# A change to a kernel

A Trainium2 kernel in Tile. Each change is traced through the code before it is run; then its result is given, and at the end why.

## The inputs

From the reference program:

~~~python
D_MODEL = 1024
BATCH = 1
SEQ = 256
DEPTH = 2
CHUNK = 64
Q_BLOCK = 128
N_MIXERS = 2
EPS = 1e-6
MLA_HEADS = 16
MLA_NOPE = 64
MLA_ROPE = 32
MLA_V = 64
MLA_Q_LORA = 384
MLA_KV_LORA = 256
MLA_IN = MLA_Q_LORA + MLA_KV_LORA + MLA_ROPE
ROPE_THETA = 10000.0
SSM_EXPAND = 2
D_INNER = SSM_EXPAND * D_MODEL
SSM_HEADDIM = 64
SSM_HEADS = D_INNER // SSM_HEADDIM
SSM_GROUPS = 4
SSM_HPG = SSM_HEADS // SSM_GROUPS
SSM_STATE = 128
SSM_CONV = 4
SSM_CHUNK = CHUNK
CONV_DIM = D_INNER + 2 * SSM_GROUPS * SSM_STATE
SSM_IN = D_INNER + CONV_DIM + SSM_HEADS
D_FF = 2816
N_EXPERTS = 8
TOP_K = 2
D_EXPERT = 2816
kernel_name = "hybrid_mla_mamba2_moe_adaln_stream"
~~~

The reference program's inputs, by name, type and shape:

~~~text
x: float32 [1, 256, 1024]
c: float32 [1, 1024]
positions: int32 [1, 256]
ada_w: float32 [2, 1024, 6144]
ada_b: float32 [2, 6144]
norm_g: float32 [2, 2, 1024]
mla_w_in: float32 [1, 1024, 672]
mla_q_norm: float32 [1, 384]
mla_kv_norm: float32 [1, 256]
mla_w_uq: float32 [1, 384, 1536]
mla_w_ukv: float32 [1, 256, 2048]
mla_w_out: float32 [1, 1024, 1024]
ssm_w_in: float32 [1, 1024, 5152]
ssm_conv_w: float32 [1, 4, 3072]
ssm_conv_b: float32 [1, 3072]
ssm_dt_bias: float32 [1, 32]
ssm_a_log: float32 [1, 32]
ssm_d: float32 [1, 32]
ssm_norm: float32 [1, 2048]
ssm_w_out: float32 [1, 2048, 1024]
ffn_w_gate: float32 [1, 1024, 2816]
ffn_w_up: float32 [1, 1024, 2816]
ffn_w_down: float32 [1, 2816, 1024]
moe_w_router: float32 [1, 1024, 8]
moe_w_gate: float32 [1, 8, 1024, 2816]
moe_w_up: float32 [1, 8, 1024, 2816]
moe_w_down: float32 [1, 8, 2816, 1024]
final_norm: float32 [1024]
~~~

## The kernel

This version passes the check below. Parts that the changes do not touch are left out, as marked.

~~~python
import math
from contextlib import ExitStack
import numpy as np
import concourse.bass as bass
import concourse.tile as tile
from concourse import mybir
from concourse.bass import ds
from concourse._compat import with_exitstack
F32 = mybir.dt.float32
F32R = mybir.dt.float32r
I32 = mybir.dt.int32
U32 = mybir.dt.uint32
AF = mybir.ActivationFunctionType
ALU = mybir.AluOpType
AX = mybir.AxisListType
PSUM = bass.MemoryType.PSUM
P = 128
S = 256
D = 1024
DC = D // P
EPS = 1e-6
NH, NOPE, ROPE, VD = 16, 64, 32, 64
QL, KVL = 384, 256
DFF = 2816
DI = 2048
SH, SHD, SG, SN = 32, 64, 4, 128
HPG = SH // SG
NE = 8
# ... lines 29 to 31 left out
C_ID, C_V, C_U, C_IOTA, C_FREQ, C_SIGN = 0, 128, 256, 384, 512, 513
NCONST = 514
# ... lines 34 to 45 left out
def rows(ap, n, off=0):
    return bass.AP(tensor=ap.tensor, offset=ap.offset + off, ap=[[P, n], [1, P]])
def bcast(ap, n, off=0, parts=P):
    return bass.AP(tensor=ap.tensor, offset=ap.offset + off, ap=[[0, parts], [1, n]])
@with_exitstack
def body(ctx: ExitStack, tc, x, c, positions, ada_w, ada_b, norm_g,
# ... lines 52 to 57 left out
    V, A, PE, G, SP = nc.vector, nc.scalar, nc.tensor, nc.gpsimd, nc.sync
    def mark(name, ap):
        if dbg is not None and name in dbg:
            SP.dma_start(dbg[name], ap)
# ... lines 62 to 81 stand in the diff
    def load(ap, k):
        n = ap.shape[1]
        t = raw(k * n).rearrange("p (k n) -> p k n", k=k)
        SP.dma_start(t, ap.rearrange("(k p) n -> p k n", p=P))
        return t
    def load8(ap):
        return [load(ap[h * 512:(h + 1) * 512, :], 4) for h in range(2)]
    def hilo(n):
        hi = hlp.tile([P, 1024], F32R, tag="whi", name="whi")
        lo = hlp.tile([P, 1024], F32R, tag="wlo", name="wlo")
        return hi[:, :n], lo[:, :n]
    def split(hi, lo, src):
        A.copy(hi, src)
        V.tensor_sub(lo, src, hi)
    def parts(w):
        k, n = w.shape[1], w.shape[2]
        step = min(k, 1024 // n)
        res = []
        for k0 in range(0, k, step):
            hi, lo = hilo(step * n)
            hi = hi.rearrange("p (k n) -> p k n", k=step)
            lo = lo.rearrange("p (k n) -> p k n", k=step)
            split(hi, lo, w[:, k0:k0 + step, :])
            res += [(hi[:, i, :], lo[:, i, :]) for i in range(step)]
        return res
    def unit8(w, c0, n):
# ... lines 108 to 149 stand in the diff
            V.scalar_tensor_tensor(acc, w[k // 4][:, k % 4, :], cond[:, k:k + 1], acc, op0=ALU.mult, op1=ALU.add)
        if keep is not None:
            return
        ps = pt()
        for m in range(4):
            PE.matmul(ps[:, m:m + 1], acc[:, m * P:(m + 1) * P], ones[:, 0:1], start=True, stop=True)
        V.tensor_add(mod[:, i, 4 * u:4 * u + 4], ps[:, :4], vecT[:, 0, 48 * i + 4 * u:48 * i + 4 * u + 4])
    gsc = pd.tile([P, 2, 2, DC], F32, name="gsc")
    def make_gsc(i, t):
        sc = mod[:, i, 24 * t + 8:24 * t + 16]
        g = vecT[:, 0, 96 + 16 * i + 8 * t:96 + 16 * i + 8 * t + 8]
        V.scalar_tensor_tensor(gsc[:, i, t, :], sc, 1.0, g, op0=ALU.add, op1=ALU.mult)
    hT_hi = pd.tile([P, DC, S], F32R, name="hT_hi")
    hT_lo = pd.tile([P, DC, S], F32R, name="hT_lo")
    def rstd_of(src, nch, scale):
        ps = pt()
        for k in range(nch):
            sq = nrm.tile([P, S], F32, tag="sq", name="sq")
            A.activation(sq, src(k), AF.Square)
            PE.matmul(ps[:, :S], ones, sq, start=(k == 0), stop=(k == nch - 1))
        r = nrm.tile([P, S], F32, tag="rstd", name="rstd")
# ... lines 171 to 215 stand in the diff
        V.tensor_scalar(kk, kk, MAGIC, None, op0=ALU.add)
        V.tensor_scalar(kk, kk, MAGIC, None, op0=ALU.subtract)
        pieces, rest = [], 2 * math.pi
        for bits in (5, 17, 26, None):
# ... lines 220 to 228 left out
        A.activation(ct, kk, AF.Sin, bias=halfpi, scale=-1.0)
        mark("ct", ct)
        mark("st", st)
        qT = mp.tile([98, NH, S], F32, name="qT")
        kT = mp.tile([98, NH, S], F32, name="kT")
# ... lines 234 to 236 left out
        G.memset(qT[96:97, :, 0:64], 1.0)
        G.memset(kT[96:98], 0.0)
        G.memset(kT[96:98, :, 192:256], NEG)
        G.memset(kT[96:97, :, 192:256], 0.0)
# ... lines 241 to 279 stand in the diff
            for k in range(n):
                g = vecT[:, 2, g0 + k:g0 + k + 1]
# ... lines 282 to 319 stand in the diff
        for part in range(2):
            ws = []
            for k in range(2):
                hi, lo = hilo(1024)
                split(hi.rearrange("p (h n) -> p h n", h=NH), lo.rearrange("p (h n) -> p h n", h=NH),
                      wh[k][:, :, part * 64:part * 64 + 64])
# ... lines 326 to 332 stand in the diff
                    V.tensor_copy(kT[0:64, 2 * t + 1, :], ps[64:128, :S])
# ... lines 334 to 358 stand in the diff
                V.reduce_max(mx[:, 0:1], sc[:, 0:128], axis=AX.X)
                V.reduce_max(mx[:, 1:2], sc[:, 128:384], axis=AX.X)
                V.tensor_scalar(mx, mx, -ATT_SCALE, None, op0=ALU.mult)
                pe = mw.tile([P, 384], F32, tag="pe", name="pe", bufs=3)
# ... lines 363 to 374 left out
                A.copy(pT, tp[:, :384])
                r0 = h2 * 64
                vs = slice(h * 64, h * 64 + 64)
                PE.matmul(ops[r0:r0 + 64, 0:128], v_sb[:, 0, vs], pT[:, 0:128], start=True, stop=True)
# ... lines 379 to 404 stand in the diff
            wg = load8(ffn_w_gate[0, :, s * 512:s * 512 + n])
            wu = load8(ffn_w_up[0, :, s * 512:s * 512 + n])
# ... lines 407 to 424 stand in the diff
        def ffn_down(s, ahi, alo, nch):
            last = s == nsl - 1
            for u in range(nch // 2):
                r0 = s * 512 + u * 256
                ws = parts(load(ffn_w_down[0, r0:r0 + 256, :], 2))
                for m in range(DC):
                    sl = slice(m * 128, (m + 1) * 128)
                    for k in range(2):
                        kk = 2 * u + k
                        mm3(yps[m // 2][:, (m % 2) * S:(m % 2 + 1) * S],
# ... lines 435 to 451 stand in the diff
        for k in range(DC):
            resid(yps[k // 2][:, (k % 2) * S:(k % 2 + 1) * S], k, 0, 1)
    mark("x2", xT)
    if stop == "ffn":
        return
    with ExitStack() as lctx:
# ... lines 458 to 469 left out
        dcol = sp1.tile([P, 16], F32, name="dcol")
# ... lines 471 to 476 left out
        V.tensor_copy(vr, cst[:, C_V:C_V + P])
        onesr = sp1.tile([P, P], F32R, name="onesr")
        V.tensor_copy(onesr, ones)
        umask = cst[:, C_U:C_U + P]
# ... lines 481 to 489 stand in the diff
        z = sp2.tile([32, S], F32, name="z")
        w = sp2.tile([32, S], F32, name="w")
        q = sp2.tile([32, S], F32, name="q")
        V.tensor_scalar(xb, ps[:32, :S], hcol[:, 0:1], None, op0=ALU.add)
        V.scalar_tensor_tensor(e, xb, -1.0, xb, op0=ALU.mult, op1=ALU.max)
        A.activation(e, e, AF.Exp, scale=-1.0)
        V.tensor_scalar(z, e, 2.0, None, op0=ALU.add)
# ... lines 497 to 502 left out
        V.scalar_tensor_tensor(q, q, 1.0, z, op0=ALU.add, op1=ALU.mult)
        V.tensor_scalar(xb, xb, 0.0, None, op0=ALU.max)
# ... lines 505 to 513 left out
        da_lo = sp1.tile([P, 2, SH], F32R, name="da_lo")
        split(da_hi, da_lo, dt_tok[:, :, 32:64])
        tail = sp1.tile([P, SH], F32, name="tail")
        tp = pt()
# ... lines 518 to 532 stand in the diff
            A.activation(t, ps, AF.Identity, bias=vecT[:, 1, 96 + ch:97 + ch], scale=cw(3))
            for j in range(1, 4):
                V.scalar_tensor_tensor(t[:, j:], ps[:, :S - j], cw(3 - j), t[:, j:],
                                       op0=ALU.mult, op1=ALU.add)
# ... lines 537 to 544 stand in the diff
        cb1 = sp1.tile([P, SG, P], F32, name="cb1")
        for g in range(SG):
            ps = pt()
            PE.matmul(ps[:, 0:256], bT[:, g, 0:128], cmT[:, g, :], start=True, stop=True)
            PE.matmul(ps[:, 256:384], bT[:, g, 128:256], cmT[:, g, 128:256], start=True, stop=True)
            V.tensor_mul(cb0[:, g, 0:128], ps[:, 0:128], umask)
            A.copy(cb0[:, g, 128:256], ps[:, 128:256])
# ... lines 552 to 562 stand in the diff
                for t in range(4):
                    PE.transpose(ps[:, t * P:(t + 1) * P], xg[:, t, j * P:(j + 1) * P], ident)
                V.tensor_tensor(xdt[:, j, :].rearrange("p (h d) -> p h d", h=HPG),
# ... lines 566 to 572 stand in the diff
            for q in range(2):
                h0 = HPG * g + 4 * q
                for j in range(2):
                    rs = []
# ... lines 577 to 587 left out
                    if j == 1:
                        ps = pt()
                        PE.matmul(ps, onesr, rs[0], start=True, stop=False)
                        PE.matmul(ps, onesr, rs[1], start=False, stop=True)
                        for i in range(4):
                            A.activation(m0[:, 4 * q + i, 128:256], ps[:, i * P:(i + 1) * P], AF.Exp,
                                         bias=tail[:, h0 + i:h0 + i + 1])
# ... lines 595 to 614 stand in the diff
            for t in range(4):
# ... lines 616 to 639 stand in the diff
    if stop == "ssm":
        return
    ep = scoped(ctx, "moe", 1, "left")
    rctx = dctx.enter_context(ExitStack())
    er = scoped(rctx, "router")
    x_tok = ep.tile([P, 2, D], F32, name="x_tok")
    wrt = er.tile([P, DC, NE], F32, name="wrt")
    SP.dma_start(wrt, moe_w_router[0].rearrange("(k p) n -> p k n", p=P))
# ... lines 648 to 684 stand in the diff
    V.tensor_copy(lgT, ps[:NE, :S])
    lg = er.tile([P, 2, NE], F32, name="lg")
    ps = pt()
    for j in range(2):
# ... lines 689 to 694 stand in the diff
    wts = er.tile([P, 2, 4], F32, name="wts")
    m12 = er.tile([P, 2, 2, NE], F32, name="m12")
    sel = ep.tile([P, 2, NE], F32, name="sel")
    gates = ep.tile([P, 2, NE], F32, name="gates")
# ... lines 699 to 718 left out
    ps = pt()
    PE.matmul(ps[:, 0:NE], umask, sel[:, 0, :], start=True, stop=True)
    PE.matmul(ps[:, NE:2 * NE], umask, sel[:, 1, :], start=True, stop=False)
    PE.matmul(ps[:, NE:2 * NE], ones, sel[:, 0, :], start=False, stop=True)
# ... lines 723 to 738 stand in the diff
    def gather(sel2, n):
        hi = ew.tile([P, 2, DC, P], F32R, tag="xe_hi", name="xe_hi")
        lo = ew.tile([P, 2, DC, P], F32R, tag="xe_lo", name="xe_lo")
        for cc in range(DC):
# ... lines 743 to 751 left out
    class Expert:
# ... lines 753 to 756 left out
        def prep(self):
# ... lines 758 to 762 left out
            A.copy(self.pT, ps[:, :S])
            self.gs = ew.tile([P, 1], F32, tag="gs", name="gs")
            self.gcol(self.gs, ps[:, S:S + 2 * NE].rearrange("p (z e) -> p z e", z=2))
# ... lines 766 to 772 stand in the diff
                for k in range(2):
                    kk = 2 * u + k
                    self.acc3(banks, n, self.xhi[:, kk, :], self.xlo[:, kk, :], *ws[k],
# ... lines 776 to 778 left out
        def acc3(banks, n, ahi, alo, whi, wlo, first, last):
            for a, w, f, l in ((ahi, whi, first, False), (ahi, wlo, False, False), (alo, whi, False, last)):
                for b in range((n + 511) // 512):
                    m = min(512, n - 512 * b)
                    PE.matmul(banks[b][:, :m], a, w[:, b * 512:b * 512 + m], start=f, stop=l)
        def silu(self, s):
            n = SL[s][1]
            self.sg = ew.tile([P, 1024], F32, tag="sg", name="sg")
# ... lines 787 to 789 left out
        def mul(self, s):
            n = SL[s][1]
            for b, bank in enumerate(self.acc["u", s]):
                m = min(512, n - 512 * b)
                sl = slice(b * 512, b * 512 + m)
                V.tensor_mul(self.sg[:, sl], self.sg[:, sl], bank[:, :m])
# ... lines 796 to 821 stand in the diff
            yhi = ew.tile([P, D], F32R, tag="yhi", name="yhi", bufs=1)
            ylo = ew.tile([P, D], F32R, tag="ylo", name="ylo", bufs=1)
            for nh in range(2):
                sl = slice(nh * 512, (nh + 1) * 512)
# ... lines 826 to 834 left out
    prev = None
    psel = None
    for e in range(NE):
        if e % 2 == 0:
            psel = ew.tile([P, 2, 2, P], F32R, tag="psel", name="psel")
# ... lines 840 to 845 stand in the diff
                    xe[0][:, i], xe[1][:, i])
        ex.stream("g", 0)
        ex.silu(0)
# ... lines 849 to 868 left out
        prev = ex
# ... lines 870 to 876 left out
        V.tensor_scalar(pos2, pos, float(P), None, op0=ALU.subtract)
# ... lines 878 to 911 left out
        ot = ew.tile([P, D], F32, tag="sg", name="ot")
# ... lines 913 to 923 left out
def kernel(**inputs):
# ... lines 925 to 929 left out
    for name, a in given:
        arrays[f"in_{name}_dram"] = a
        args.append(nc.dram_tensor(f"in_{name}_dram", a.shape, mybir.dt.from_np(a.dtype),
                                   kind="ExternalInput").ap())
    args.append(nc.dram_tensor("out_0_dram", (1, S, D), F32, kind="ExternalOutput").ap())
# ... lines 935 to 938 left out
~~~

## The check

Each version is built for the chip and then run in the instruction-level simulator with its race detector on. The run must end, and the outputs must be finite and agree with the reference within bounds. A version can fail by a data race, a semaphore race, a deadlock, NaN or inf, wrong values, a read of memory that it has not written, or a refusal by the build. The simulator fills memory that was never written with NaN and refuses most reads of bytes that still belong to an earlier tile. Tile gives a tile its slot at its first write; tiles of one tag take their slots in the order in which the code first writes them, while other ready work may be reordered; a deadlock over slots is found when the kernel is built.

## Change 1, to the kernel above

~~~diff
--- before.py
+++ after.py
@@ -62,20 +62,16 @@
     per = ctx.enter_context(tc.tile_pool(name="per", bufs=1, side="left"))
     rawp = ctx.enter_context(tc.tile_pool(name="rawp", bufs=8, side="left"))
     hlp = ctx.enter_context(tc.tile_pool(name="hlp", bufs=4, side="left"))
+    xctx = ctx.enter_context(ExitStack())
+    px = xctx.enter_context(tc.tile_pool(name="px", bufs=1, side="right"))
     dctx = ctx.enter_context(ExitStack())
     pd = dctx.enter_context(tc.tile_pool(name="pd", bufs=1, side="right"))
     nrm = dctx.enter_context(tc.tile_pool(name="nrm", bufs=2, side="right"))
     def scoped(ectx, name, bufs=1, side="right"):
         return ectx.enter_context(tc.tile_pool(name=name, bufs=bufs, side=side, reuse_waits="tile"))
-    psA = ctx.enter_context(tc.tile_pool(name="psA", bufs=4, space=PSUM))
-    psB = ctx.enter_context(tc.tile_pool(name="psB", bufs=2, space=PSUM))
-    psT = ctx.enter_context(tc.tile_pool(name="psT", bufs=2, space=PSUM))
-    def pa():
-        return psA.tile([P, 512], F32, tag="pa", name="pa")
-    def pb():
-        return psB.tile([P, 512], F32, tag="pb", name="pb")
+    psum = ctx.enter_context(tc.tile_pool(name="psum", bufs=8, space=PSUM))
     def pt():
-        return psT.tile([P, 512], F32, tag="pt", name="pt")
+        return psum.tile([P, 512], F32, tag="pt", name="pt")
     def raw(n):
         t = rawp.tile([P, 2048], F32, tag="raw", name="raw")
         return t[:, :n]
@@ -108,42 +104,30 @@
         return parts(w[0][:, :, c0:c0 + n]) + parts(w[1][:, :, c0:c0 + n])
     def cols(ws, sl):
         return [(hi[:, sl], lo[:, sl]) for hi, lo in ws]
-    cst = per.tile([P, NCONST], F32, name="cst")
-    SP.dma_start(cst, consts)
-    xctx = ExitStack()
-    x_in = scoped(xctx, "xin").tile([P, 2, D], F32, name="x_in")
-    SP.dma_start(x_in, x[0].rearrange("(j p) d -> p j d", p=P))
     cT = pd.tile([P, DC], F32, name="cT")
     SP.dma_start(cT, c.rearrange("o (k p) -> p (o k)", p=P))
-    vecs = pd.tile([P, 3, P], F32, name="vecs")
-    SP.dma_start(vecs[0:96, 0, :], rows(ada_b, 96))
-    SP.dma_start(vecs[96:128, 0, :], rows(norm_g, 32))
-    ident = cst[:, C_ID:C_ID + P]
+    cond = pd.tile([P, DC], F32, name="cond")
+    A.activation(cond, cT, AF.Silu)
     ones = per.tile([P, P], F32, name="ones")
+    g2row = per.tile([P, D], F32, name="g2row")
     V.memset(ones, 1.0)
     eps_t = per.tile([P, 1], F32, name="eps_t")
     V.memset(eps_t, EPS)
     halfpi = per.tile([P, 1], F32, name="halfpi")
     V.memset(halfpi, math.pi / 2)
-    cond = pd.tile([P, DC], F32, name="cond")
-    A.activation(cond, cT, AF.Silu)
-    xT = pd.tile([P, DC, S], F32, name="xT")
-    for q in range(4):
-        ps = pt()
-        for i in range(4):
-            cc, j = 2 * q + i // 2, i % 2
-            PE.transpose(ps[:, i * P:(i + 1) * P], x_in[:, j, cc * P:(cc + 1) * P], ident)
-        V.tensor_copy(xT[:, 2 * q:2 * q + 2, :], ps.rearrange("p (a s) -> p a s", a=2))
-    xctx.close()
+    cst = per.tile([P, NCONST], F32, name="cst")
+    ident = cst[:, C_ID:C_ID + P]
+    vecs = pd.tile([P, 3, P], F32, name="vecs")
     vecT = pd.tile([P, 3, P], F32, name="vecT")
     mod = pd.tile([P, 2, 48], F32, name="mod")
     def vec_block(b, n):
         ps = pt()
         PE.transpose(ps[:, :n], vecs[:n, b, :], ident[:n, :n])
         V.tensor_copy(vecT[:, b, :n], ps[:, :n])
-    vec_block(0, 128)
-    def ada_unit(i, u, keep=None):
+    def ada_unit(i, u, keep=None, between=None):
         w = load8(ada_w[i, :, u * 512:(u + 1) * 512])
+        if between is not None:
+            between()
         acc = nrm.tile([P, 512], F32, tag="acc", name="acc") if keep is None else keep
         V.tensor_scalar(acc, w[0][:, 0, :], cond[:, 0:1], None, op0=ALU.mult)
         for k in range(1, DC):
@@ -171,45 +155,66 @@
         A.activation(r, ps[:, :S], AF.Sqrt, bias=eps_t, scale=scale)
         V.reciprocal(r, r)
         return r
-    def normmod(i, t, full=None):
+    def normmod(i, t):
         r = rstd_of(lambda k: xT[:, k, :], DC, 1.0 / D)
         for k in range(DC):
             g, sh = gsc[:, i, t, k:k + 1], mod[:, i, 24 * t + k:24 * t + k + 1]
             tt = nrm.tile([P, S], F32, tag="tt", name="tt")
-            V.tensor_mul(tt, xT[:, k, :], r)
-            if full is None:
-                hh = nrm.tile([P, S], F32, tag="hh", name="hh")
-            else:
-                hh = full[:, k, :]
-            A.activation(hT_hi[:, k, :], tt, AF.Identity, bias=sh, scale=g)
-            V.tensor_scalar(hh, tt, g, sh, op0=ALU.mult, op1=ALU.add)
-            V.tensor_sub(hT_lo[:, k, :], hh, hT_hi[:, k, :])
+            V.scalar_tensor_tensor(tt, xT[:, k, :], g, r, op0=ALU.mult, op1=ALU.mult)
+            A.activation(hT_hi[:, k, :], tt, AF.Identity, bias=sh)
+            V.scalar_tensor_tensor(hT_lo[:, k, :], tt, sh, hT_hi[:, k, :], op0=ALU.add, op1=ALU.subtract)
     def mm3(ps, pairs, first=True, last=True, skip=False):
         n = len(pairs)
         for i, ((whi, wlo), (ahi, alo)) in enumerate(pairs):
             PE.matmul(ps, whi, ahi, start=(first and i == 0), stop=False, skip_group_check=skip)
             PE.matmul(ps, whi, alo, start=False, stop=False, skip_group_check=skip)
             PE.matmul(ps, wlo, ahi, start=False, stop=(last and i == n - 1), skip_group_check=skip)
+    def kouter(regions, act):
+        n = len(act)
+        for k in range(n):
+            for ps, first, ws, sl in regions:
+                mm3(ps, [((ws[k][0][:, sl], ws[k][1][:, sl]), act[k])], first=first and k == 0,
+                    last=k == n - 1, skip=True)
+    def halves(ps, ws):
+        return [(ps[:, t * S:(t + 1) * S], t == 0, ws, slice(t * 128, (t + 1) * 128)) for t in range(2)]
     def resid(ps, k, i, t):
         V.scalar_tensor_tensor(xT[:, k, :], ps, mod[:, i, 24 * t + 16 + k:24 * t + 17 + k], xT[:, k, :],
                                op0=ALU.mult, op1=ALU.add)
-    for u in range(4):
-        ada_unit(0, u)
+    xT = px.tile([P, DC, S], F32, name="xT")
+    with ExitStack() as ictx:
+        x_in = scoped(ictx, "xin").tile([P, 2, D], F32, name="x_in")
+        def x_load():
+            SP.dma_start(x_in, x[0].rearrange("(j p) d -> p j d", p=P))
+        def vec_load():
+            SP.dma_start(cst, consts)
+            SP.dma_start(vecs[0:96, 0, :], rows(ada_b, 96))
+            SP.dma_start(vecs[96:128, 0, :], rows(norm_g, 32))
+            SP.dma_start(vecs[0:3, 2, :], rows(mla_q_norm, 3))
+            SP.dma_start(vecs[3:5, 2, :], rows(mla_kv_norm, 2))
+            SP.dma_start(vecs[5:21, 2, :], rows(ssm_norm, 16))
+            vec_block(0, 128)
+            vec_block(2, 21)
+        ada_unit(0, 0, between=vec_load)
+        ada_unit(0, 1, between=x_load)
+        for q in range(4):
+            ps = pt()
+            for i in range(4):
+                cc, j = 2 * q + i // 2, i % 2
+                PE.transpose(ps[:, i * P:(i + 1) * P], x_in[:, j, cc * P:(cc + 1) * P], ident)
+            A.copy(xT[:, 2 * q:2 * q + 2, :], ps.rearrange("p (a s) -> p a s", a=2))
+        ada_unit(0, 2)
+        ada_unit(0, 3)
     make_gsc(0, 0)
     with ExitStack() as lctx:
         mp = scoped(lctx, "mla")
         pctx = lctx.enter_context(ExitStack())
         mi = scoped(pctx, "mlap")
-        SP.dma_start(vecs[0:3, 2, :], rows(mla_q_norm, 3))
-        SP.dma_start(vecs[3:5, 2, :], rows(mla_kv_norm, 2))
-        SP.dma_start(vecs[5:21, 2, :], rows(ssm_norm, 16))
         pos_i = nrm.tile([P, S], I32, tag="sq", name="pos_i")
         SP.dma_start(pos_i, bcast(positions, S))
-        vec_block(2, 21)
         ct = mp.tile([P, S], F32, name="ct")
         st = mp.tile([P, S], F32, name="st")
         ang = nrm.tile([P, S], F32, tag="tt", name="ang")
-        kk = nrm.tile([P, S], F32, tag="hh", name="kk")
+        kk = nrm.tile([P, S], F32, tag="rstd", name="kk")
         V.tensor_copy(ang, pos_i)
         V.tensor_scalar(ang, ang, cst[:, C_FREQ:C_FREQ + 1], None, op0=ALU.mult)
         V.tensor_scalar(kk, ang, 1.0 / (2 * math.pi), None, op0=ALU.mult)
@@ -241,39 +246,29 @@
         G.memset(kT[96:97, :, 64:128], NEG)
         normmod(0, 0)
         mark("h", hT_hi.bitcast(F32))
-        wa = load8(mla_w_in[0, :, 0:512])
-        wb = load(mla_w_in[0, :, 512:672], DC)
         act = [(hT_hi[:, k, :], hT_lo[:, k, :]) for k in range(DC)]
+        wkv = [load(mla_w_in[0, h * 512:(h + 1) * 512, QL:QL + KVL + ROPE], 4) for h in range(2)]
+        wq = [load(mla_w_in[0, h * 512:(h + 1) * 512, 0:QL], 4) for h in range(2)]
+        ws = []
+        for k0, n in ((0, 3), (3, 1), (4, 3), (7, 1)):
+            hi, lo = hilo(n * 320)
+            hi = hi.rearrange("p (k n) -> p k n", k=n)
+            lo = lo.rearrange("p (k n) -> p k n", k=n)
+            for d0, s0, m in ((0, 0, 288), (288, 272, 16), (304, 256, 16)):
+                split(hi[:, :, d0:d0 + m], lo[:, :, d0:d0 + m], wkv[k0 // 4][:, k0 % 4:k0 % 4 + n, s0:s0 + m])
+            ws += [(hi[:, i, :], lo[:, i, :]) for i in range(n)]
         pr = mi.tile([P, 5, S], F32, name="pr")
-        for u in range(3):
-            if u < 2:
-                ws = unit8(wa, u * 256, 256)
-            else:
-                ws = []
-                for h in range(2):
-                    hi, lo = hilo(4 * 192)
-                    hi = hi.rearrange("p (k n) -> p k n", k=4)
-                    lo = lo.rearrange("p (k n) -> p k n", k=4)
-                    for d0, s0, m in ((0, 0, 160), (160, 144, 16), (176, 128, 16)):
-                        split(hi[:, :, d0:d0 + m], lo[:, :, d0:d0 + m], wb[:, 4 * h:4 * h + 4, s0:s0 + m])
-                    ws += [(hi[:, i, :], lo[:, i, :]) for i in range(4)]
-            for t in range(2):
-                m = 64 if (u == 2 and t == 1) else 128
-                ps = pa()
-                sl = slice(t * 128, t * 128 + m)
-                mm3(ps[:m, :S], list(zip(cols(ws, sl), act)))
-                if m == 128:
-                    A.copy(pr[:, 2 * u + t, :], ps[:, :S])
-                else:
-                    t1 = mi.tile([32, S], F32, tag="t1", name="t1")
-                    t2 = mi.tile([32, S], F32, tag="t2", name="t2")
-                    V.tensor_mul(t1, ps[0:32, :S], ct[0:32, :])
-                    V.tensor_mul(t2, ps[32:64, :S], st[32:64, :])
-                    V.tensor_add(kT[64:96, 0, :], t1, t2)
+        ps, ps2 = pt(), pt()
+        kouter(halves(ps, ws) + [(ps2[:64, :S], True, ws, slice(256, 320))], act)
+        A.copy(pr[:, 3:5, :], ps.rearrange("p (t s) -> p t s", t=2))
+        t1 = mi.tile([32, S], F32, name="t1")
+        t2 = mi.tile([32, S], F32, name="t2")
+        V.tensor_mul(t1, ps2[0:32, :S], ct[0:32, :])
+        V.tensor_mul(t2, ps2[32:64, :S], st[32:64, :])
+        V.tensor_add(kT[64:96, 0, :], t1, t2)
         for h0, n in ((1, 1), (2, 2), (4, 4), (8, 8)):
             G.tensor_copy(kT[64:96, h0:h0 + n, :], kT[64:96, 0:n, :])
-        lat = []
-        for k0, n, g0 in ((0, 3, 0), (3, 2, 3)):
+        def latent(k0, n, g0):
             r = rstd_of(lambda k: pr[:, k0 + k, :], n, 1.0 / (n * P))
             hi = mi.tile([P, n, S], F32R, name=f"lat_hi{k0}")
             lo = mi.tile([P, n, S], F32R, name=f"lat_lo{k0}")
@@ -282,38 +277,13 @@
                 nt = nrm.tile([P, S], F32, tag="tt", name="nt")
                 V.scalar_tensor_tensor(nt, pr[:, k0 + k, :], g, r, op0=ALU.mult, op1=ALU.mult)
                 split(hi[:, k, :], lo[:, k, :], nt)
-            lat.append([(hi[:, k, :], lo[:, k, :]) for k in range(n)])
-        cq, ckv = lat
-        for b in range(2):
-            for i in range(2):
-                wh = load(mla_w_uq[0, :, (2 * b + i) * 384:(2 * b + i + 1) * 384], 3)
-                wh = wh.rearrange("p k (h n) -> p k h n", h=4)
-                hi, lo = hilo(3 * 256)
-                hi = hi.rearrange("p (k h n) -> p k h n", k=3, h=4)
-                lo = lo.rearrange("p (k h n) -> p k h n", k=3, h=4)
-                split(hi, lo, wh[:, :, :, 0:64])
-                h0 = b * 8 + i * 4
-                for t in range(2):
-                    ps = pa()
-                    mm3(ps[:, :S], [((hi[:, k, 2 * t:2 * t + 2, :], lo[:, k, 2 * t:2 * t + 2, :]), cq[k])
-                                    for k in range(3)])
-                    A.copy(qT[0:64, h0 + 2 * t, :], ps[0:64, :S])
-                    V.tensor_copy(qT[0:64, h0 + 2 * t + 1, :], ps[64:128, :S])
-                hi, lo = hilo(3 * 256)
-                hi = hi.rearrange("p (z k h n) -> p z k h n", z=2, k=3, h=4)
-                lo = lo.rearrange("p (z k h n) -> p z k h n", z=2, k=3, h=4)
-                for zz, d0, m, s0 in ((0, 0, 32, 64), (1, 0, 16, 80), (1, 16, 16, 64)):
-                    split(hi[:, zz, :, :, d0:d0 + m], lo[:, zz, :, :, d0:d0 + m], wh[:, :, :, s0:s0 + m])
-                sums = []
-                for zz, tab in ((0, ct), (1, st)):
-                    ps = pa()
-                    mm3(ps[:, :S], [((hi[:, zz, k], lo[:, zz, k]), cq[k]) for k in range(3)])
-                    tt = mi.tile([P, S], F32, tag=f"qr{zz}", name="qr", bufs=2)
-                    V.tensor_mul(tt, ps[:, :S], tab)
-                    sums.append(tt)
-                V.tensor_add(sums[0], sums[0], sums[1])
-                for q in range(4):
-                    A.copy(qT[64:96, h0 + q, :], sums[0][32 * q:32 * q + 32, :])
+            return [(hi[:, k, :], lo[:, k, :]) for k in range(n)]
+        ckv = latent(3, 2, 3)
+        ws = parts(wq[0]) + parts(wq[1])
+        ps, ps2 = pt(), pt()
+        for reg, k in ((ps[:, 0:S], 0), (ps[:, S:2 * S], 1), (ps2[:, 0:S], 2)):
+            mm3(reg, list(zip(cols(ws, slice(k * P, (k + 1) * P)), act)))
+            A.copy(pr[:, k, :], reg)
         v_sb = mp.tile([P, 2, NH * VD], F32, name="v_sb")
         wh = [load(mla_w_ukv[0, k * P:(k + 1) * P, :], 1)[:, 0, :].rearrange("p (h n) -> p h n", h=NH)
               for k in range(2)]
@@ -326,7 +296,7 @@
                 ws.append((hi, lo))
             if part == 0:
                 for t in range(8):
-                    ps = pa()
+                    ps = pt()
                     sl = slice(t * 128, (t + 1) * 128)
                     mm3(ps[:, :S], list(zip(cols(ws, sl), ckv)))
                     A.copy(kT[0:64, 2 * t, :], ps[0:64, :S])
@@ -334,25 +304,56 @@
             else:
                 for j in range(2):
                     for nh in range(2):
-                        ps = pa()
+                        ps = pt()
                         sl, js = slice(nh * 512, nh * 512 + 512), slice(j * 128, j * 128 + 128)
                         mm3(ps, list(zip(cols(ckv, js), cols(ws, sl))))
                         A.copy(v_sb[:, j, sl], ps)
+        cq = latent(0, 3, 0)
+        for b in range(2):
+            for i in range(2):
+                wh = load(mla_w_uq[0, :, (2 * b + i) * 384:(2 * b + i + 1) * 384], 3)
+                wh = wh.rearrange("p k (h n) -> p k h n", h=4)
+                hi, lo = hilo(3 * 256)
+                hi = hi.rearrange("p (k h n) -> p k h n", k=3, h=4)
+                lo = lo.rearrange("p (k h n) -> p k h n", k=3, h=4)
+                split(hi, lo, wh[:, :, :, 0:64])
+                h0 = b * 8 + i * 4
+                for t in range(2):
+                    ps = pt()
+                    mm3(ps[:, :S], [((hi[:, k, 2 * t:2 * t + 2, :], lo[:, k, 2 * t:2 * t + 2, :]), cq[k])
+                                    for k in range(3)])
+                    A.copy(qT[0:64, h0 + 2 * t, :], ps[0:64, :S])
+                    V.tensor_copy(qT[0:64, h0 + 2 * t + 1, :], ps[64:128, :S])
+                hi, lo = hilo(3 * 256)
+                hi = hi.rearrange("p (z k h n) -> p z k h n", z=2, k=3, h=4)
+                lo = lo.rearrange("p (z k h n) -> p z k h n", z=2, k=3, h=4)
+                for zz, d0, m, s0 in ((0, 0, 32, 64), (1, 0, 16, 80), (1, 16, 16, 64)):
+                    split(hi[:, zz, :, :, d0:d0 + m], lo[:, zz, :, :, d0:d0 + m], wh[:, :, :, s0:s0 + m])
+                sums = []
+                for zz, tab in ((0, ct), (1, st)):
+                    ps = pt()
+                    mm3(ps[:, :S], [((hi[:, zz, k], lo[:, zz, k]), cq[k]) for k in range(3)])
+                    tt = mi.tile([P, S], F32, tag=f"qr{zz}", name="qr", bufs=2)
+                    V.tensor_mul(tt, ps[:, :S], tab)
+                    sums.append(tt)
+                V.tensor_add(sums[0], sums[0], sums[1])
+                for q in range(4):
+                    A.copy(qT[64:96, h0 + q, :], sums[0][32 * q:32 * q + 32, :])
         mark("qT", qT)
         mark("kT", kT)
         mark("v", v_sb)
         pctx.close()
         mw = scoped(lctx, "mlaw", 2)
-        for u in range(4, 12):
-            ada_unit(0, u)
-        make_gsc(0, 1)
-        mark("mod0", mod[:, 0, :])
+        wo = load8(mla_w_out[0, :, 0:512]), load8(mla_w_out[0, :, 512:1024])
         oT_hi, oT_lo = hT_hi, hT_lo
+        yps = [pt() for _ in range(2)]
         for hp in range(NH // 2):
-            ops = pb()
+            if hp % 2 == 0:
+                ws = parts(wo[0][hp // 4][:, hp % 4:hp % 4 + 2, :])
+            ops = pt()
             for h2 in range(2):
                 h = 2 * hp + h2
-                sc = pa()
+                sc = pt()
                 PE.matmul(sc[:, 0:128], qT[:, h, 0:128], kT[:, h, 0:128], start=True, stop=True)
                 PE.matmul(sc[:, 128:384], qT[:, h, 128:256], kT[:, h, :], start=True, stop=True)
                 mx = mw.tile([P, 2], F32, tag="mx", name="mx")
@@ -379,26 +380,33 @@
                 PE.matmul(ops[r0:r0 + 64, 128:256], v_sb[:, 0, vs], pT[:, 128:256], start=True, stop=False)
                 PE.matmul(ops[r0:r0 + 64, 128:256], v_sb[:, 1, vs], pT[:, 256:384], start=False, stop=True)
             split(oT_hi[:, hp, :], oT_lo[:, hp, :], ops[:, :S])
-        mark("o", oT_hi.bitcast(F32))
+            kk = hp % 2
+            for m in range(4):
+                sl = slice(m * P, (m + 1) * P)
+                mm3(yps[m // 2][:, (m % 2) * S:(m % 2 + 1) * S],
+                    [((ws[kk][0][:, sl], ws[kk][1][:, sl]), (oT_hi[:, hp, :], oT_lo[:, hp, :]))],
+                    first=(hp == 0 and m % 2 == 0), last=(hp == NH // 2 - 1), skip=True)
+            if hp < 6:
+                ada_unit(0, 4 + hp)
+        make_gsc(0, 1)
+        for m in range(4):
+            resid(yps[m // 2][:, (m % 2) * S:(m % 2 + 1) * S], m, 0, 0)
         act = [(oT_hi[:, k, :], oT_lo[:, k, :]) for k in range(DC)]
-        for u2 in range(2):
-            wr = load8(mla_w_out[0, :, u2 * 512:(u2 + 1) * 512])
-            for u in range(2):
-                ws = unit8(wr, u * 256, 256)
-                for t in range(2):
-                    ps = pa()
-                    sl = slice(t * 128, (t + 1) * 128)
-                    mm3(ps[:, :S], list(zip(cols(ws, sl), act)))
-                    resid(ps[:, :S], 4 * u2 + 2 * u + t, 0, 0)
+        for u in range(2):
+            ws = unit8(wo[1], u * 256, 256)
+            ps = pt()
+            for t in range(2):
+                mm3(ps[:, t * S:(t + 1) * S], list(zip(cols(ws, slice(t * P, (t + 1) * P)), act)))
+            for t in range(2):
+                resid(ps[:, t * S:(t + 1) * S], 4 + 2 * u + t, 0, 0)
     mark("x1", xT)
     if stop == "mla":
         return
-    g2acc = pd.tile([P, D], F32, name="g2acc")
     with ExitStack() as lctx:
         fw = scoped(lctx, "ffn", 2)
         normmod(0, 1)
         act = [(hT_hi[:, k, :], hT_lo[:, k, :]) for k in range(DC)]
-        yps = [pa() for _ in range(4)]
+        yps = [pt() for _ in range(4)]
         nsl = (DFF + 511) // 512
         def ffn_gu(s):
             n = min(512, DFF - 512 * s)
@@ -407,18 +415,18 @@
             ahi = fw.tile([P, 4, S], F32R, tag="ahi", name="ahi")
             alo = fw.tile([P, 4, S], F32R, tag="alo", name="alo")
             for u in range(n // 256):
-                sgs = []
-                for w in (wg, wu):
-                    ws = unit8(w, u * 256, 256)
-                    ps = pb()
-                    for t in range(2):
-                        sl = slice(t * 128, (t + 1) * 128)
-                        mm3(ps[:, t * S:(t + 1) * S], list(zip(cols(ws, sl), act)))
-                    if w is wg:
-                        sg = fw.tile([P, 512], F32, tag="sg", name="sg")
-                        A.activation(sg, ps, AF.Silu)
-                    else:
-                        V.tensor_mul(sg, sg, ps)
+                pg, pu = pt(), pt()
+                wgs = unit8(wg, u * 256, 256)
+                if s == 0 and u == 0:
+                    wus = unit8(wu, u * 256, 256)
+                    kouter(halves(pg, wgs) + halves(pu, wus), act)
+                else:
+                    kouter(halves(pg, wgs), act)
+                    wus = unit8(wu, u * 256, 256)
+                    kouter(halves(pu, wus), act)
+                sg = fw.tile([P, 512], F32, tag="sg", name="sg")
+                A.activation(sg, pg, AF.Silu)
+                V.tensor_mul(sg, sg, pu)
                 a2 = sg.rearrange("p (t s) -> p t s", t=2)
                 split(ahi[:, 2 * u:2 * u + 2, :], alo[:, 2 * u:2 * u + 2, :], a2)
             return ahi, alo, n // P
@@ -435,17 +443,26 @@
                             [((ws[k][0][:, sl], ws[k][1][:, sl]), (ahi[:, kk, :], alo[:, kk, :]))],
                             first=(s == 0 and kk == 0 and m % 2 == 0),
                             last=(last and kk == nch - 1), skip=True)
+        def last_gate(u):
+            acc = nrm.tile([P, 512], F32, tag="acc", name="acc")
+            ada_unit(1, u, keep=acc)
+            sl = slice((u - 10) * 512, (u - 9) * 512)
+            ps = pt()
+            PE.matmul(ps, ones, acc, start=True, stop=True)
+            V.tensor_add(g2row[:, sl], ps, g2row[:, sl])
+        SP.dma_start(g2row, bcast(ada_b, D, off=2 * 6 * D - D))
+        todo = [(0, 10), (0, 11)] + [(1, u) for u in range(12)]
         prev = None
         for s in range(nsl):
             cur = ffn_gu(s)
             if prev is not None:
                 ffn_down(s - 1, *prev)
             prev = cur
-            for u in (2 * s, 2 * s + 1):
-                if u < 10:
-                    ada_unit(1, u)
+            for i, u in todo[14 * s // nsl:14 * (s + 1) // nsl]:
+                if i == 1 and u >= 10:
+                    last_gate(u)
                 else:
-                    ada_unit(1, u, keep=g2acc[:, (u - 10) * 512:(u - 9) * 512])
+                    ada_unit(i, u)
         ffn_down(nsl - 1, *prev)
         make_gsc(1, 0)
         make_gsc(1, 1)
@@ -481,9 +498,11 @@
         normmod(1, 0)
         act = [(hT_hi[:, k, :], hT_lo[:, k, :]) for k in range(DC)]
         wr = load(ssm_w_in[0, :, 5120:5152], DC)
-        ws = parts(wr)
-        ps = pb()
-        mm3(ps[:32, :S], list(zip(ws, act)))
+        wb = load8(ssm_w_in[0, :, 4096:4608])
+        wdt = parts(wr)
+        wb0 = unit8(wb, 0, 256)
+        ps, psb0 = pt(), pt()
+        kouter(halves(psb0, wb0) + [(ps[:32, :S], True, wdt, slice(0, 32))], act)
         dd = sp2.tile([64, S], F32, name="dd")
         xb = sp2.tile([32, S], F32, name="xb")
         e = sp2.tile([32, S], F32, name="e")
@@ -518,15 +537,13 @@
         PE.matmul(tp[:, :SH], vr, da_hi[:, 0, :], start=True, stop=False)
         PE.matmul(tp[:, :SH], vr, da_lo[:, 0, :], start=False, stop=True)
         V.tensor_copy(tail, tp[:, :SH])
-        def proj4(col, evac):
-            wr = load8(ssm_w_in[0, :, col:col + 512])
-            for u in range(2):
-                ws = unit8(wr, u * 256, 256)
-                for t in range(2):
-                    ps = pb()
-                    sl = slice(t * 128, (t + 1) * 128)
-                    mm3(ps[:, :S], list(zip(cols(ws, sl), act)))
-                    evac(2 * u + t, ps[:, :S])
+        def unit(w, u, evac, ps=None):
+            if ps is None:
+                ws = unit8(w, u * 256, 256)
+                ps = pt()
+                kouter(halves(ps, ws), act)
+            for t in range(2):
+                evac(2 * u + t, ps[:, t * S:(t + 1) * S])
         def conv(dst, ps, ch):
             cw = lambda j: vecT[:, 1, 24 * j + ch:24 * j + ch + 1]
             t = sc_.tile([P, S], F32, tag="cv", name="cv")
@@ -537,8 +554,11 @@
             A.activation(dst, t, AF.Silu)
         bT = sp2.tile([P, SG, S], F32, name="bT")
         cmT = sp2.tile([P, SG, S], F32, name="cmT")
-        proj4(4096, lambda t, ps: conv(bT[:, t, :], ps, 16 + t))
-        proj4(4608, lambda t, ps: conv(cmT[:, t, :], ps, 20 + t))
+        unit(wb, 0, lambda t, ps: conv(bT[:, t, :], ps, 16 + t), ps=psb0)
+        unit(wb, 1, lambda t, ps: conv(bT[:, t, :], ps, 16 + t))
+        wc = load8(ssm_w_in[0, :, 4608:5120])
+        for u in range(2):
+            unit(wc, u, lambda t, ps: conv(cmT[:, t, :], ps, 20 + t))
         mark("bT", bT)
         mark("cT", cmT)
         cb0 = sp1.tile([P, SG, S], F32, name="cb0")
@@ -552,11 +572,7 @@
             V.tensor_mul(cb1[:, g, :], ps[:, 256:384], umask)
         tctx.close()
         sw = scoped(lctx, "ssmw", 2)
-        def ssm_in(g):
-            xg = sw.tile([P, 4, S], F32, tag="xg", name="xg")
-            zg = sw.tile([P, 4, S], F32, tag="zg", name="zg")
-            proj4(2048 + 512 * g, lambda t, ps: conv(xg[:, t, :], ps, 4 * g + t))
-            proj4(512 * g, lambda t, ps: A.activation(zg[:, t, :], ps, AF.Silu))
+        def ssm_xdt(g, xg):
             xdt = sw.tile([P, 2, 512], F32, tag="xdt", name="xdt")
             for j in range(2):
                 ps = pt()
@@ -566,7 +582,7 @@
                                 ps.rearrange("p (h d) -> p h d", h=HPG),
                                 dt_tok[:, j, HPG * g:HPG * g + HPG].unsqueeze(2).to_broadcast([P, HPG, SHD]),
                                 ALU.mult)
-            return xg, zg, xdt
+            return xdt
         def ssm_decay(g):
             m0 = sw.tile([P, HPG, S], F32, tag="m0", name="m0", bufs=1)
             m1 = sw.tile([P, HPG, P], F32, tag="m1", name="m1", bufs=1)
@@ -595,20 +611,22 @@
             V.tensor_mul(m0, m0, cb0[:, g, :].unsqueeze(1).to_broadcast([P, HPG, S]))
             V.tensor_mul(m1, m1, cb1[:, g, :].unsqueeze(1).to_broadcast([P, HPG, P]))
             return m0, m1
-        yps = [pa() for _ in range(4)]
-        def ssm_out(g, xg, zg, xdt, m0, m1):
-            for t in range(4):
-                ps = pb()
-                for h2 in range(2):
-                    h = 2 * t + h2
-                    o = ps[64 * h2:64 * h2 + 64, 0:256]
+        yps = [pt() for _ in range(4)]
+        def ssm_y(g, xg, zg, xdt, m0, m1):
+            for t2 in range(2):
+                ps = pt()
+                for h4 in range(4):
+                    h = 4 * t2 + h4
+                    o = ps[64 * (h % 2):64 * (h % 2) + 64, (h4 // 2) * S:(h4 // 2 + 1) * S]
                     hs = slice(h * 64, h * 64 + 64)
                     PE.matmul(o, xdt[:, 0, hs], m0[:, h, :], start=True, stop=False, skip_group_check=True)
                     PE.matmul(o[:, 128:256], xdt[:, 1, hs], m1[:, h, :], start=False, stop=True,
                               skip_group_check=True)
-                V.scalar_tensor_tensor(xg[:, t, :], xg[:, t, :], dcol[:, 4 * g + t:4 * g + t + 1], ps[:, :S],
-                                       op0=ALU.mult, op1=ALU.add)
-                V.tensor_mul(xg[:, t, :], xg[:, t, :], zg[:, t, :])
+                for i in range(2):
+                    t = 2 * t2 + i
+                    V.scalar_tensor_tensor(xg[:, t, :], xg[:, t, :], dcol[:, 4 * g + t:4 * g + t + 1],
+                                           ps[:, i * S:(i + 1) * S], op0=ALU.mult, op1=ALU.add)
+                    V.tensor_mul(xg[:, t, :], xg[:, t, :], zg[:, t, :])
             r = rstd_of(lambda k: xg[:, k, :], 4, 1.0 / 512)
             yhi = sw.tile([P, 4, S], F32R, tag="yhi", name="yhi", bufs=1)
             ylo = sw.tile([P, 4, S], F32R, tag="ylo", name="ylo", bufs=1)
@@ -616,24 +634,41 @@
                 gn = vecT[:, 2, 5 + 4 * g + t:6 + 4 * g + t]
                 V.scalar_tensor_tensor(xg[:, t, :], xg[:, t, :], gn, r, op0=ALU.mult, op1=ALU.mult)
                 split(yhi[:, t, :], ylo[:, t, :], xg[:, t, :])
-            for u in range(2):
-                r0 = g * 512 + u * 256
-                ws = parts(load(ssm_w_out[0, r0:r0 + 256, :], 2))
-                for m in range(DC):
-                    sl = slice(m * 128, (m + 1) * 128)
-                    for k in range(2):
-                        kk = 2 * u + k
-                        mm3(yps[m // 2][:, (m % 2) * S:(m % 2 + 1) * S],
-                            [((ws[k][0][:, sl], ws[k][1][:, sl]), (yhi[:, kk, :], ylo[:, kk, :]))],
-                            first=(g == 0 and kk == 0 and m % 2 == 0),
-                            last=(g == SG - 1 and kk == 3), skip=True)
+            return yhi, ylo
+        def ssm_out(g, u, yhi, ylo):
+            r0 = g * 512 + u * 256
+            ws = parts(load(ssm_w_out[0, r0:r0 + 256, :], 2))
+            for m in range(DC):
+                sl = slice(m * 128, (m + 1) * 128)
+                for k in range(2):
+                    kk = 2 * u + k
+                    mm3(yps[m // 2][:, (m % 2) * S:(m % 2 + 1) * S],
+                        [((ws[k][0][:, sl], ws[k][1][:, sl]), (yhi[:, kk, :], ylo[:, kk, :]))],
+                        first=(g == 0 and kk == 0 and m % 2 == 0),
+                        last=(g == SG - 1 and kk == 3), skip=True)
         prev = None
         for g in range(SG):
-            cur = ssm_in(g)
+            xg = sw.tile([P, 4, S], F32, tag="xg", name="xg")
+            zg = sw.tile([P, 4, S], F32, tag="zg", name="zg")
+            cx = lambda t, ps: conv(xg[:, t, :], ps, 4 * g + t)
+            cz = lambda t, ps: A.activation(zg[:, t, :], ps, AF.Silu)
+            wx = load8(ssm_w_in[0, :, 2048 + 512 * g:2560 + 512 * g])
+            unit(wx, 0, cx)
             if prev is not None:
-                ssm_out(g - 1, *prev)
-            prev = cur + ssm_decay(g)
-        ssm_out(SG - 1, *prev)
+                y = ssm_y(g - 1, *prev)
+            unit(wx, 1, cx)
+            wz = load8(ssm_w_in[0, :, 512 * g:512 * g + 512])
+            unit(wz, 0, cz)
+            if prev is not None:
+                ssm_out(g - 1, 0, *y)
+            m = ssm_decay(g)
+            unit(wz, 1, cz)
+            if prev is not None:
+                ssm_out(g - 1, 1, *y)
+            prev = (xg, zg, ssm_xdt(g, xg)) + m
+        y = ssm_y(SG - 1, *prev)
+        ssm_out(SG - 1, 0, *y)
+        ssm_out(SG - 1, 1, *y)
         for k in range(DC):
             resid(yps[k // 2][:, (k % 2) * S:(k % 2 + 1) * S], k, 1, 0)
     mark("x3", xT)
@@ -648,37 +683,13 @@
     wrt_hi = er.tile([P, DC, NE], F32R, name="wrt_hi")
     wrt_lo = er.tile([P, DC, NE], F32R, name="wrt_lo")
     split(wrt_hi, wrt_lo, wrt)
-    fn_row = ep.tile([P, D], F32, name="fn_row")
-    SP.dma_start(fn_row, bcast(final_norm, D))
-    g2row = ep.tile([P, D], F32, name="g2row")
-    SP.dma_start(g2row, bcast(ada_b, D, off=2 * 6 * D - D))
-    for nh in range(2):
-        ps = pt()
-        PE.matmul(ps, ones, g2acc[:, nh * 512:(nh + 1) * 512], start=True, stop=True)
-        V.tensor_add(g2row[:, nh * 512:(nh + 1) * 512], ps, g2row[:, nh * 512:(nh + 1) * 512])
     ej = ep.tile([P, 2, S + 2 * NE], F32R, name="ej")
     zero = er.tile([P, 1], F32, name="zero")
     V.memset(zero, 0.0)
     V.tensor_copy(ej, zero.unsqueeze(2).to_broadcast([P, 2, S + 2 * NE]))
     for j in range(2):
         V.tensor_copy(ej[:, j, j * P:(j + 1) * P], ident)
-    for q in range(4):
-        ps = pt()
-        for i in range(4):
-            cc, j = 2 * q + i % 2, i // 2
-            PE.transpose(ps[:, i * P:(i + 1) * P], xT[:, cc, j * P:(j + 1) * P], ident)
-        V.tensor_copy(x_tok[:, :, 2 * q * P:(2 * q + 2) * P], ps.rearrange("p (j n) -> p j n", j=2))
-    hfull = er.tile([P, DC, S], F32, name="hfull")
-    normmod(1, 1, full=hfull)
-    htok_hi = ep.tile([P, 2, D], F32R, name="htok_hi")
-    htok_lo = ep.tile([P, 2, D], F32R, name="htok_lo")
-    for j in range(2):
-        for q in range(2):
-            ps = pt()
-            for i in range(4):
-                cc = 4 * q + i
-                PE.transpose(ps[:, i * P:(i + 1) * P], hfull[:, cc, j * P:(j + 1) * P], ident)
-            split(htok_hi[:, j, q * 512:(q + 1) * 512], htok_lo[:, j, q * 512:(q + 1) * 512], ps)
+    normmod(1, 1)
     ps = pt()
     mm3(ps[:NE, :S], [((wrt_hi[:, k, :], wrt_lo[:, k, :]), (hT_hi[:, k, :], hT_lo[:, k, :])) for k in range(DC)])
     lgT = er.tile([NE, S], F32, name="lgT")
@@ -689,6 +700,15 @@
         PE.transpose(ps[:, j * NE:(j + 1) * NE], lgT[:, j * P:(j + 1) * P], ident[:NE, :NE])
     V.tensor_copy(lg, ps[:, :2 * NE].rearrange("p (j n) -> p j n", j=2))
     mark("lg", lg)
+    htok_hi = ep.tile([P, 2, D], F32R, name="htok_hi")
+    htok_lo = ep.tile([P, 2, D], F32R, name="htok_lo")
+    for j in range(2):
+        for q in range(2):
+            for src, dst in ((hT_hi, htok_hi), (hT_lo, htok_lo)):
+                ps = pt()
+                for i in range(4):
+                    PE.transpose(ps[:, i * P:(i + 1) * P], src[:, 4 * q + i, j * P:(j + 1) * P].bitcast(F32), ident)
+                A.copy(dst[:, j, q * 512:(q + 1) * 512], ps)
     top = er.tile([P, 2, 8], F32, name="top")
     tix = er.tile([P, 2, 8], U32, name="tix")
     tif = er.tile([P, 2, 8], F32, name="tif")
@@ -723,16 +743,9 @@
     V.tensor_mul(pos, ps[:, :2 * NE].rearrange("p (j n) -> p j n", j=2), sel)
     V.tensor_scalar(pos, pos, 1.0, None, op0=ALU.subtract)
     mark("pos", pos)
-    cmx = er.tile([P, 1], F32, name="cmx")
-    cnt_i = ep.tile([P, 1], I32, name="cnt_i")
-    ps = pt()
-    PE.matmul(ps[:, 0:NE], ones, sel[:, 0, :], start=True, stop=False)
-    PE.matmul(ps[:, 0:NE], ones, sel[:, 1, :], start=False, stop=True)
-    V.reduce_max(cmx, ps[:, 0:NE], axis=AX.X)
-    V.tensor_copy(cnt_i, cmx)
     iota = cst[:, C_IOTA:C_IOTA + P]
     dctx.close()
-    ew = scoped(ctx, "moew", 2)
+    ew = scoped(ctx, "moew", 2, "left")
     def slots(dst, posc):
         for j in range(2):
             V.tensor_scalar(dst[:, j, :], iota, posc(j), None, op0=ALU.is_equal)
@@ -766,7 +779,7 @@
         def stream(self, which, s):
             w = self.wg if which == "g" else self.wu
             c0, n = SL[s]
-            banks = [pa() for _ in range(2)]
+            banks = [pt() for _ in range(2)]
             for u in range(4):
                 wr = load(w[u * 256:u * 256 + 256, c0:c0 + n], 2)
                 ws = parts(wr)
@@ -796,26 +809,26 @@
             self.a[s] = self.sg
         def tr(self, s):
             n = SL[s][1] // P
-            hi = ew.tile([P, 8, P], F32R, tag="at_hi", name="at_hi")
-            lo = ew.tile([P, 8, P], F32R, tag="at_lo", name="at_lo")
+            self.at[s] = []
             for q in range(0, n, 4):
                 m = min(4, n - q)
+                hi = ew.tile([P, 4, P], F32R, tag="at_hi", name="at_hi")
+                lo = ew.tile([P, 4, P], F32R, tag="at_lo", name="at_lo")
                 ps = pt()
                 for i in range(m):
                     PE.transpose(ps[:, i * P:(i + 1) * P], self.a[s][:, (q + i) * P:(q + i + 1) * P], ident)
                 pv = ps[:, :m * P].rearrange("p (k n) -> p k n", k=m)
-                split(hi[:, q:q + m, :], lo[:, q:q + m, :], pv)
-            self.at[s] = (hi, lo)
+                split(hi[:, :m, :], lo[:, :m, :], pv)
+                self.at[s] += [(hi[:, i, :], lo[:, i, :]) for i in range(m)]
         def down(self, s):
             c0, n = SL[s]
-            ahi, alo = self.at[s]
             if s == 0:
-                self.y = [pb() for _ in range(2)]
+                self.y = [pt() for _ in range(2)]
             for q in range(0, n // P, 2):
                 ws = parts(load(self.wd[c0 + q * P:c0 + (q + 2) * P, :], 2))
                 for k in range(2):
                     kk = q + k
-                    self.acc3(self.y, D, ahi[:, kk, :], alo[:, kk, :], *ws[k],
+                    self.acc3(self.y, D, *self.at[s][kk], *ws[k],
                               c0 + kk == 0, c0 // P + kk == DFF // P - 1)
         def scatter(self):
             yg = ew.tile([P, D], F32, tag="sg", name="yg")
@@ -840,6 +853,23 @@
             for i in range(2):
                 slots(psel[:, :, i, :], lambda j: pos[:, j, e + i:e + i + 1])
             xe = gather(psel, 2)
+        if e == 0:
+            for q in range(4):
+                ps = pt()
+                for i in range(4):
+                    cc, j = 2 * q + i % 2, i // 2
+                    PE.transpose(ps[:, i * P:(i + 1) * P], xT[:, cc, j * P:(j + 1) * P], ident)
+                V.tensor_copy(x_tok[:, :, 2 * q * P:(2 * q + 2) * P], ps.rearrange("p (j n) -> p j n", j=2))
+            cmx = ep.tile([P, 1], F32, name="cmx")
+            cnt_i = ep.tile([P, 1], I32, name="cnt_i")
+            ps = pt()
+            PE.matmul(ps[:, 0:NE], ones, sel[:, 0, :], start=True, stop=False)
+            PE.matmul(ps[:, 0:NE], ones, sel[:, 1, :], start=False, stop=True)
+            V.reduce_max(cmx, ps[:, 0:NE], axis=AX.X)
+            V.tensor_copy(cnt_i, cmx)
+            xctx.close()
+            fn_row = ep.tile([P, D], F32, name="fn_row")
+            SP.dma_start(fn_row, bcast(final_norm, D))
         i = e % 2
         ex = Expert(moe_w_gate[0, e], moe_w_up[0, e], moe_w_down[0, e], psel[:, :, i, :],
                     lambda dst, src, e=e: V.reduce_sum(dst, src[:, :, e], axis=AX.X),
~~~

### Trace

1. Hunks in order.
- Pools: psA/psB/psT become one `psum` pool, 8 banks, tag `pt`. New pool `px` on the right for `xT`.
- Start: `cst`, `vecs` and x loads move into `between` hooks; `g2row` goes to `per`.
- `normmod` uses fused ops; new `kouter` and `halves`.
- MLA: KV projection first, Q later; tag `hh` is dropped; the out projection is half fused into attention.
- FFN: gate and up by `kouter`; the `todo` list; `last_gate`.
- SSM: `unit`, `ssm_y`, split `ssm_out`.
- Router: `htok` from transposed hi and lo. MoE: `ew` on the left, late `x_tok`, `at_*` halved per tile.

2. PSUM slots. Can eight shared banks fill with tiles nobody frees? In MoE the old tags capped live tiles at 4+2+2 in code order, and the printed expert code makes the same tiles, so at most 8 live there. In the FFN, `yps` holds 4, `pg, pu` 2, and one is passing in `ada_unit`: 7. In MLA `yps` holds 2, with `ops`, `sc` and `tp` short-lived. In the SSM loop `yps` holds 4; each `unit`, `ssm_y` or decay bank is evacuated in its own block. `psb0` lives from `kouter` to its `evac`, before `yps` is first written. No cycle of slots.

3. Written bits in `kouter`. `halves` gives t=0 `first=True` and t=1 False. At k=0, t=0 starts and clears the whole bank; t=1 finds clear bits and overwrites. At k=1..7 both add. The Trainium skill's PSUM page states this idiom: start only on the first matmul in the bank. `ps2[:64, :S]` and `ps[:32, :S]` are other banks, each with its own start.

4. MLA `yps`: hp=0 gives m=0 start on bank 0, m=1 none, m=2 start on bank 1, m=3 none. For hp=1..7 all add, with stop at 7. `ws` at hp=6 is `wo[0][1][:, 2:4, :]`, rows 6 and 7 of the heads' chunks; `ws[kk]` with kk = hp%2 picks the right one. The Q groups share a bank with two starts, but the first group is complete before the second start clears bits, and data stays.

5. `ssm_y`: t2=0, h4=0 writes partitions 0–63, columns 0:256, then adds at 128:256; h4=1 does partitions 64–127; h4=2 restarts quadrants 0–1 at columns 256:512. Does that restart spoil h4=0? Its two matmuls were issued before, and TensorE's matmuls complete in order, so only spent bits clear. Reads map i=0 to t=2·t2, heads 4·t2 and +1: right.

6. Weight slots. `hlp` has 4 per tag. KV: widths 960, 320, 960, 320 fill 4 tiles, all used by one `kouter`. Q: n=384, step 2, so 2+2 tiles. First FFN unit: 2+2. SSM: 1+2. Never 5. `rawp` has 8: `wo` holds 4 and each `ada_unit` takes 2; the latter are freed by VectorE work that needs nothing from `wo`.

7. KV columns: source width 288; destination 288:304 takes 272:288 and 304:320 takes 256:272, the swapped rope halves as before. `pr[:, 3:5]` comes from KV, `pr[:, 0:3]` from Q; `latent(0, 3, 0)` runs after Q is written.

8. First reads after moved writes. `ident` is sliced before `cst` is loaded, but its first use, in `vec_block`, follows the DMA inside `vec_load`. `vecT` is written there before `ada_unit(0, 0)` adds it. `vecs[0:21, 2]` has all 21 rows loaded. `xT` is filled before `normmod`.

9. Modulation. Units 4..9 run at hp 0..5, giving columns 16..39: the residual (16–23), shift (24–31), scale (32–39). Columns 40–47 need units 10 and 11, first in `todo`. Slices for s=0..5 are 0:2, 2:4, 4:7, 7:9, 9:11, 11:14, all 14. `last_gate` sums `acc` over partitions by `ones` into 512 columns and adds once; offset 11264 is layer 1's last gate. One PSUM input only.

10. `normmod`: x·g·r, then hi = round(tt+sh), lo = (tt+sh)−hi. Same mathematics. Output F32R is as in `split`. The transposes read hi and lo as F32 with an F32 identity, and `A.copy` rounds values already rounded, so nothing is lost.

11. SSM rotation. `xg` has 2 slots: at g, `xg(g)` is new and `xg(g-1)` still in use. `m0`/`m1` (one slot) are rewritten by `ssm_decay(g)` after `ssm_y(g-1)`. `yhi` for g is written after `ssm_out(g-1, 1)` in code order. `ssm_xdt` reads `xg` before `ssm_y` alters it.

12. MLA space, bytes: `per` 6752, `rawp` 65536, `hlp` 32768, `px` 8192, `pd` 20032, `nrm` 10240, `mla` 43008, `mlap` 21504: 208032 against about 208 KiB (224−16 KiB). The older layout was 2048 more, because of `hh`. In MoE, `px` adds 8192, `at_*` gives back 8192 (2 tags × 2 slots × 2048), `g2row` is moved, and `cmx` adds 32. No growth of weight.

13. Pool lifetimes. `px` opens before `pd` on the right; `dctx` closes before `xctx`, so the side's stack order holds, though `ew` opened on the left between. `sel`, `pos` and `cst` survive `dctx.close()`; `xT` is read at e=0 just before `xctx.close()`. `x_tok` is transposed there, before any `scatter`.

14. `at_*`: an 8-chunk slice now uses both slots. Could `tr(s+1)` placed before `down(s)` block? The caller's order is left out. Even so, its split would wait on `down(s)`, whose inputs are already written and whose banks remain obtainable, so no cycle appears from the printed methods.

15. Weighing: no printed line yields a fault. The riskiest new access is the shared-bank accumulation in `kouter`, closed by `first=first and k == 0` with only t=0 true; next is the halved `at_*` storage with its hidden call order. The forecast is a pass.

Verdict before the run: it passes the check (chance of passing: 79 in 100).

### Result

The version passed the check.

## Why change 1 passed

A near version read memory that it had not written, or went out of bounds:

~~~text
RuntimeError: Attempt to read data for sbuf tensor cst_87 (id: 12) accessed memory that's uninitialized
~~~

From that version to this one:

~~~diff
--- before.py
+++ after.py
@@ -186,6 +186,6 @@
         def x_load():
             SP.dma_start(x_in, x[0].rearrange("(j p) d -> p j d", p=P))
+        def vec_load():
             SP.dma_start(cst, consts)
-        def vec_load():
             SP.dma_start(vecs[0:96, 0, :], rows(ada_b, 96))
             SP.dma_start(vecs[96:128, 0, :], rows(norm_g, 32))
~~~

The riskiest place is the constant tile. `ident = cst[:, C_ID:C_ID + P]` is now only a view taken before any load. Its first printed reader is `PE.transpose(ps[:, :n], vecs[:n, b, :], ident[:n, :n])` in `vec_block`, called at the end of `vec_load`, which `ada_unit(0, 0, between=vec_load)` runs. In this version `SP.dma_start(cst, consts)` is the first line of `vec_load`, so the write precedes the read in program order and Tile, which records dependencies as the code is traced, makes the transpose wait for the DMA.

The near version had that line in `x_load`, which runs only in the later call `ada_unit(0, 1, between=x_load)`. `vec_block(0, 128)` then came first, with no earlier writer to wait for. The message names `cst_87` as uninitialized; it does not name the reader, which is likely this transpose.

The deciding rule comes from the code's call order together with the check: a tile must be written before the first read in program order, and the simulator fails most reads of bytes never written, the read of `cst` in the message among them. In the kernel before the change, `SP.dma_start(cst, consts)` stood directly after the tile, ahead of every reader.

The trace in hindsight. Step 8 decided it: it names the `cst` load inside `vec_load` as the line ahead of the first `ident` use, the line that the near version had in `x_load` instead. Step 15 ranks other risks first.

Step 12 holds: the `hh` tag took 2048, and the 4096 that `g2row` adds to `per` replaces the 4096 of `g2acc`, a tile of `pd` that the change removes. With `g2acc` counted in `pd`, the older MLA layout was 210080, 2048 more than 208032.

Step 14 rests on the left-out caller of `tr` and `down`; the expert part of step 2 does too. The pass settles, for the build and simulator, the doubts on PSUM slots, halved `at_*` tiles and space. It does not settle the chip.

To carry over. When loads are moved into callbacks that run at different points, list the order in which the callbacks execute, and check that each tile's load comes before its first reader, including readers that go through a view taken earlier.
